# A change to a kernel

A Trainium2 kernel in raw Bass. Each change is traced through the code before it is run; then its result is given, and at the end why.

## The inputs

From the reference program:

~~~python
D_MODEL = 1024
BATCH = 1
SEQ = 256
DEPTH = 1
CHUNK = 64
N_MEM = 256
EPS = 1e-6
SB_HEADS = 8
SB_HEAD_DIM = 64
SB_WIDTH = SB_HEADS * SB_HEAD_DIM
SB_Q_BLOCK = 128
GDN_HEADS = 4
GDN_HEAD_DIM = 128
GDN_WIDTH = GDN_HEADS * GDN_HEAD_DIM
CONV_WIDTH = 4
X_HEADS = 4
X_HEAD_DIM = D_MODEL // X_HEADS
PEER_HEADS = 8
PEER_KEYS = 128
PEER_EXPERTS = PEER_KEYS * PEER_KEYS
PEER_TOPK = 16
PEER_QDIM = 256
PEER_TOKEN_BLOCK = 128
IN_SPLIT_SIZES = (SB_WIDTH, SB_WIDTH, SB_WIDTH, GDN_WIDTH, GDN_WIDTH, GDN_WIDTH, GDN_WIDTH,
                  GDN_HEADS, GDN_HEADS, D_MODEL, D_MODEL)
IN_COLS = 3 * SB_WIDTH + 4 * GDN_WIDTH + 2 * GDN_HEADS + 2 * D_MODEL
GLA_HEADS = 4
GLA_DK = 128
GLA_DV = 128
GLA_LOWRANK = 16
GLA_TAU = 16.0
GLA_QK = GLA_HEADS * GLA_DK
GLA_V = GLA_HEADS * GLA_DV
SGU_GROUPS = 4
SGU_GROUP_DIM = 128
SGU_BLOCK = 128
SGU_W = SGU_GROUPS * SGU_GROUP_DIM
PEER_DKEY = 256
PEER_NKEYS = 128
PEER_EXPERTS_2 = PEER_NKEYS * PEER_NKEYS
def setup_inputs(seed=0):
    out = dict(first_inputs(seed))
    for name, value in second_inputs(seed + 1).items():
        if name != "x":
            out[name + "_2"] = value
    return out
def setup_inputs(seed=0):
    import zlib
    import numpy as np
    out = dict(_drawn_inputs(seed))
    spreads = {}
    factors = {'g_cross': 3.327,
     'g_mem': 2.79,
     'gla_norm_g_2': 67.424,
     'sgu_ln_g_2': 154.462,
     'sgu_ln_b_2': 156.218,
     'sgu_b_2': 74.261,
     'g_peer': 3.065,
     'norm2_g_2': 21.175}
    for name, (base, spread) in spreads.items():
        noise = np.random.default_rng([zlib.crc32(name.encode()), seed]).standard_normal(out[name].shape)
        drawn = base * np.exp(spread * noise) if base else spread * noise
        out[name] = __import__('jax').numpy.asarray(drawn.astype(out[name].dtype))
    for name, factor in factors.items():
        out[name] = (out[name] * factor).astype(out[name].dtype)
    return out
~~~

## The kernel

This version passes the check below. Parts that the changes do not touch are left out, as marked.

~~~python
import numpy as np
import concourse.bass as bass
from concourse import mybir
from contextlib import ExitStack
F32 = mybir.dt.float32
F32R = mybir.dt.float32r
U32 = mybir.dt.uint32
ALU = mybir.AluOpType
ACT = mybir.ActivationFunctionType
AX = mybir.AxisListType
D = 1024
WR = 4
UR = 8
FD = 384
# ... lines 15 to 21 stand in the diff
EPS = 1e-6
NEG = -1e30
# ... lines 24 to 58 left out
    def up(self, *step):
        self.count += self.by
        self.values[step] = self.count
        return self.handle, self.by
    def at(self, *step):
        return self.handle, self.values.get(step, 1) if Signal.counting else self.values[step]
# ... lines 65 to 72 left out
    def take(self, use, *freed):
        n = self.n
        self.n += 1
        self.turn[use] = n
        self.freed.append(freed)
        old = self.freed[n - len(self.places)] if n >= len(self.places) else ()
        return self.place(use), [s.at(*step) for s, *step in old]
    def index(self, use):
        return (self.turn.get(use, 0) if Signal.counting else self.turn[use]) % len(self.places)
    def place(self, use):
        return self.places[self.index(use)]
# ... lines 84 to 86 left out
        beat = next(s, None)
# ... lines 88 to 91 left out
        beat = next(first[2], None)
# ... lines 93 to 97 left out
    def wait_ge(self, *a):
        return self
    def then_inc(self, *a):
        return self
# ... lines 102 to 105 left out
    max = max_index = match_replace = dma_start = indirect_dma_start = matmul
def P1(n):
# ... lines 108 to 127 stand in the diff
        with ExitStack() as early:
            se = lambda name: early.enter_context(nc.sbuf_tensor(name, [128, 2048], F32R))
# ... lines 130 to 134 left out
        BIG = sb("big_sb", [128, 32768])
# ... lines 136 to 139 left out
        NT = sb("nt_sb", [128, 4096])
# ... lines 141 to 153 left out
        GATE = sb("gate_sb", [128, 2, 128])
        H = sb("h_sb", [128, 128])
# ... lines 156 to 159 left out
        banks = [NP[:, 0:512], NP[:, 512:1024]] + [ctx.enter_context(nc.psum_tensor(f"bank{i}", [128, 512], F32)) for i in range(2, 8)]
        cm = lambda i: CST[:, i * 128:(i + 1) * 128]
# ... lines 162 to 167 stand in the diff
        hcol = lambda c, h: c[:, h:h + 1]
        f32 = lambda ap: ap.bitcast(F32)
# ... lines 170 to 172 left out
        def small(n, *name):
            if name not in columns:
                columns[name] = sum(c[1] for c in columns.values()), n
# ... lines 176 to 193 left out
        SQ = [r4(ROW[:, 0:512]), r4(R[:, 4096:4608])]
        SK = r4(R[:, 4608:5632])
# ... lines 196 to 208 left out
        GM = BIG[:, :].rearrange("p (b c t) -> p b c t", b=2, c=128)
# ... lines 210 to 219 left out
        GLU = {1: ACT.Gelu, 2: ACT.Gelu_apprx_tanh}
# ... lines 221 to 225 left out
        HB = [NT[:, o:o + 512].rearrange("p (c t) -> p c t", c=4) for o in (1024, 1536, 3072, 3584)]
# ... lines 227 to 235 left out
        (norm_a, norm_v, norm_g, norm_p, split_a, split_v, split_g, proj_p, proj_a, conv_v, conv_a, beta_a, beta_v,
         gdn_p, gdn_a, gdn_v, gdn_g, stick_p, stick_a, stick_v, mix_p, mix_v, mix_a, mem_a, mem_v, cross_p, cross_a, cross_v,
         row_p, row_a, sel_p, sel_a, sel_v, dot_v, dot_a, dot_g, dense_p, dense_a, dense_v, gate_p, gate_a, gate_v, val_p, val_a, val_v, low_v, fin_v,
# ... lines 239 to 248 left out
        ring_a, ring_b, ring_c, ring_m = Ring(banks[2:4]), Ring(banks[4:6]), Ring(banks[6:8]), Ring(banks[0:2])
# ... lines 250 to 264 left out
        def sync_program(e):
# ... lines 266 to 282 left out
            def weights():
# ... lines 284 to 286 left out
                def up(t, half_, beats):
                    for n in range(2):
                        yield beats[n]
                        chunk(("up", 1, t, half_, n), UP[1, half_] + n, (mix_p, "up", 1, t, half_, n))
# ... lines 291 to 344 left out
                def up(t, h, n):
                    chunk(("up", 2, t, h, n), UP[2, h] + n, (mix_p, "up", 2, t, h, n))
# ... lines 347 to 372 left out
            def rows():
# ... lines 374 to 376 left out
                yield T_VAL[1][0] + 10
                e.wait_ge(*gate_p.at("mm", 1, 0, 31))
# ... lines 379 to 387 left out
                e.wait_ge(*low_v.at("sum", 1))
# ... lines 389 to 392 left out
                yield T_VAL[2][0] + 10
                e.wait_ge(*gate_p.at("mm", 2, 0, 31))
                e.dma_start(ROW[0:1, :], a["rows"][R_FINAL2:R_FINAL2 + 1, :]).then_inc(*row_in.up("final", 2))
# ... lines 396 to 402 stand in the diff
                        e.wait_ge(*proj_p.at("gbt"))
                    else:
                        e.wait_ge(*sel_p.at("s", 1, (n - 2) // 8, (n - 2) % 8 // 2))
                    e.dma_start(SUB[:, n % 2, :], a["subk1"][h]).then_inc(*sub_in[n % 2].up(t, h))
            def dense(l):
                for c in range(128):
                    yield dense_beat(l, c - DR) + 0.2
                    if c == 0:
                        e.wait_ge(*proj_p.at("mm", ("mv", 3) if l == 1 else ("in2", 15)))
                    if c >= DR:
                        e.wait_ge(*dense_p.at("c", l, c - DR))
                    e.dma_start(UT[:, c % DR, :], a[f"ut{l}"][c]).then_inc(*ut_in[c % DR].up(l, c))
# ... lines 415 to 421 stand in the diff
                        e.wait_ge(*(dense_v.at("w", l, 31) if s < 4 else dense_p.at("c", l, 127)))
                    else:
# ... lines 424 to 426 left out
            def store():
                for t in range(2):
                    yield T_VAL[2][0] + T_VAL[2][1] * LAST[t] + 10
# ... lines 430 to 433 left out
            in_turn(first(), weights(), weights2(), rows(), subkeys(), dense(1), values(1), dense(2), values(2), store())
            for t in range(2):
                e.wait_ge(*out_in[t].at(1))
        def tensor_program(e):
            def take(ring, use, *done):
                bank, free = ring.take(use, *done)
                for f in free:
                    e.wait_ge(*f)
                return bank
# ... lines 443 to 452 left out
            def cols(use, beat):
                yield beat
                bk = take(ring_a, use, (proj_a, "ev", use))
# ... lines 456 to 462 left out
                i.then_inc(*proj_p.up("mm", use))
            def rows2(use, beat):
                yield beat
                bk = take(ring_a, use, (proj_a, "ev", use))
# ... lines 467 to 473 left out
                i.then_inc(*proj_p.up("mm", use))
# ... lines 475 to 480 left out
            def norm_x():
                yield 8
                e.wait_ge(*ident_in.at("all"))
                for t in range(2):
                    yield from transposed(ring_a, ("x",), t, XS[:, t, :], ((8, 9), (14, 15))[t], "xs", norm_v)
# ... lines 486 to 518 left out
            def gdn(t):
# ... lines 520 to 543 left out
                e.wait_ge(*gdn_v.at(t, "gm"))
# ... lines 545 to 658 left out
            def up(l, t, half_, src, beats, ready):
                for n in range(2):
                    use = ("up", l, t, half_, n)
                    w, landed = weight(use)
                    for c in range(4):
                        yield beats[n] + 0.85 * c
                        if c == 0:
                            bk = take(ring_a, use, (mix_v, "up", l, t, half_, n))
                            if n == 0:
                                for r in ready:
                                    e.wait_ge(*r)
                            e.wait_ge(*landed)
                        for k in range(4):
                            i = e.matmul(hs(bk, c), w[:, k * 512 + c * 128:k * 512 + (c + 1) * 128], src[:, k * 128:(k + 1) * 128],
                                         start=k == 0, stop=k == 3)
                    i.then_inc(*mix_p.up(*use))
# ... lines 675 to 688 left out
            def cross(t):
                s = s2 = LATER * t
                yield from transposed(ring_a, ("cross",), t, XB[t], (231.8 + s, 233.6 + s), "xs", norm_v)
                for n in range(2):
                    bk = None
                    for m in range(2):
                        for c in range(2):
                            yield 235.6 + s + 6.8 * n + 3.4 * m + 1.7 * c
                            use = ("cq", 1, t, 2 * n + m)
                            if m == 0 and c == 0:
                                bk = take(ring_a, ("cq", t, n), (cross_a, "q", t, n))
# ... lines 700 to 707 left out
                for n in range(2):
                    yield 251.8 + s + 1.9 * n
                    bk = take(ring_a, ("score", t, n), (cross_a, "exp", t, 2 * n + 1))
# ... lines 711 to 717 left out
                for n in range(2):
                    yield 266.1 + s2 + 1.8 * n
                    bk = take(ring_a, ("pt", t, n), (cross_a, "pt", t, n))
# ... lines 721 to 724 left out
                for n in range(2):
                    yield 269.4 + s2 + 2.3 * n
                    bk = take(ring_a, ("o", t, n), (cross_a, "o", t, n))
# ... lines 728 to 736 left out
            def mixer1(t):
                if t == 0:
                    yield from up(1, 0, 0, OSB[0], (169.4, 172.8), [stick_a.at("out", 0, 1)])
                    yield from up(1, 0, 1, OG[0], (176.2, 179.6), [gdn_v.at(0, "og")])
                    yield from square(("sq", 1), 0, 213, mix_v.at("mg", 1, 0, 1))
                else:
                    yield from up(1, 1, 0, OSB[1], (290, 293.4), [stick_a.at("out", 1, 1)])
                    yield from up(1, 1, 1, OG[1], (297, 300.4), [gdn_v.at(1, "og")])
                    yield from square(("sq", 1), 1, 304, mix_v.at("mg", 1, 1, 1))
                yield from cross(t)
            def mixer2(t):
                s = 46 * t
                yield from up(2, t, 0, Y2[t][:, 0:512], (1201 + s, 1204.4 + s), [gla_v.at(t, "ya")])
                yield from up(2, t, 1, Y2[t][:, 512:1024], (1208 + s, 1211.5 + s), [sgu_v.at(t, "yb")])
                yield from square(("sq", 2), t, 1217 + s, mix_v.at("mg", 2, t, 1))
            def peer_norm(l, t):
# ... lines 753 to 762 stand in the diff
                    if h == 0:
                        e.wait_ge(*norm_a.at("tab", "peer", l, t, 1))
                    w, landed = weight(use)
                    e.wait_ge(*landed)
                    for c in range(2):
                        for k in range(8):
# ... lines 769 to 777 stand in the diff
                        sp = h % 2 if l == 1 else 0
                        if l == 1:
                            e.wait_ge(*sub_in[sp].at(t, h))
                        elif t == 0 and h == 0:
                            e.wait_ge(*subk2_in.at("all"))
                        for c in range(2):
# ... lines 784 to 790 stand in the diff
                    i = e.transpose(hs(bk, w), EF[:, t, w, :], ident)
                i.then_inc(*gate_p.up("et", l, t))
            def dense(l):
                for c in range(128):
                    yield dense_beat(l, c)
                    if c % 4 == 0:
                        bk = take(ring_b, ("h", l, c // 4), (dense_a, "h", l, c // 4))
                        if c == 0:
                            e.wait_ge(*norm_a.at("tab", "peer", l, 1, 1))
                    e.wait_ge(*ut_in[c % DR].at(l, c))
                    for k in range(8):
                        i = e.matmul(hs(bk, c % 4), UT[:, c % DR, k * 128:(k + 1) * 128], TN[1][:, k, :], start=k == 0, stop=k == 7)
                    i.then_inc(*dense_p.up("c", l, c))
            def gates(l, t):
                T, dt = T_GATE[l, t]
                ab = gate_places(t)
                yield T - 2
                bk = take(ring_c, ("at", l, t), (gate_a, "at", l, t))
                if t:
                    e.wait_ge(*sel_v.at("gf", l, 1, 3))
                else:
                    e.wait_ge(*dot_v.at("mu", l, 7))
                e.transpose(bk[:, 0:128], GATE[:, 1, :] if t else H[:, :], ident).then_inc(*gate_p.up("at", l, t))
# ... lines 814 to 820 stand in the diff
                    i.then_inc(*gate_p.up("mm", l, t, j))
            def values(l):
                for s, (c, ts) in enumerate(STEPS):
# ... lines 824 to 826 left out
                    if s == 0:
                        yield T_VAL[l][0]
                        for x in range(2):
                            take(ring_b, ("sums", l, x), (fin_v, "fin", l, 1, 1))
                    for part, (x, y) in enumerate(((gh, VH), (gl, VH), (gh, VL))):
                        yield T_VAL[l][0] + T_VAL[l][1] * s + 0.6 * part
# ... lines 833 to 850 left out
            def keys():
                bks = [None] * 4
                for t in range(2):
                    for n in range(4):
                        yield ((1051.5, 1055, 1073, 1076.4), (1084, 1087.4, 1090.8, 1094.2))[t][n]
                        if t == 0:
                            bks[n] = take(ring_a if n < 2 else ring_b, ("kv", n), (kv_a, n, 1))
# ... lines 858 to 869 left out
            def proj2():
                yield 1098
                bk = take(ring_a, ("alr",), (proj_a, "alr"))
# ... lines 873 to 939 left out
        def scalar_program(e):
            def act(out, in_, func, scale=1.0, bias=0.0, **kw):
                return e.activation(out, in_, func, bias=bias, scale=scale, **kw)
            def copy(out, in_, scale=1.0):
                return act(out, in_, ACT.Copy, scale)
# ... lines 945 to 997 left out
            def proj():
                for n in range(22):
# ... lines 1000 to 1002 left out
                    e.wait_ge(*proj_p.at("mm", use))
# ... lines 1004 to 1030 left out
            def betas():
                yield 30
                e.wait_ge(*proj_p.at("gb"))
                copy(SUB[0:8, 1, :], ring_a.place(("gb",))[0:8, 0:256]).then_inc(*proj_a.up("gb0"))
                yield 33
                e.wait_ge(*proj_p.at("gbt"))
                copy(gb, ring_a.place(("gb",))[:, 256:272]).then_inc(*proj_a.up("gb"))
# ... lines 1038 to 1048 left out
            def memory_hi():
                yield 173.3
                e.wait_ge(*proj_p.at("mm", ("in", 21)))
# ... lines 1052 to 1054 left out
            def memory():
                for use, b in [(("mk", n), 190 + 5.7 * n) for n in range(3)] + [(("mv", n), 206 + 7 * n) for n in range(2)] + [
# ... lines 1057 to 1059 left out
                    e.wait_ge(*proj_p.at("mm", use))
# ... lines 1061 to 1175 left out
            def mixer1(t):
# ... lines 1177 to 1184 left out
                for n in range(2):
# ... lines 1186 to 1189 left out
                    copy(half(XB[t], n), ring_a.place(("cq", t, n))[:, :]).then_inc(*cross_a.up("q", t, n))
                for h in range(4):
# ... lines 1192 to 1196 left out
                    act(PP[t][:, h, :], ring_a.place(("score", t, n))[:, j * 256:(j + 1) * 256], ACT.Exp, 1.0 / 16, small(4, "mx", t)[:, h:h + 1],
                        accum_out=small(4, "sum", t)[:, h:h + 1]).then_inc(*cross_a.up("exp", t, h))
                for n in range(2):
                    yield 266.8 + s2 + 1.8 * n
                    e.wait_ge(*cross_p.at("pt", t, n))
                    copy(PT[t][:, 4 * n:4 * n + 4, :], r4(ring_a.place(("pt", t, n))[:, :])).then_inc(*cross_a.up("pt", t, n))
                for n in range(2):
                    yield 271.4 + s2 + 2 * n
                    e.wait_ge(*cross_p.at("o", t, n))
                    copy(half(TA, n), ring_a.place(("o", t, n))[:, :]).then_inc(*cross_a.up("o", t, n))
            def peer_norm(l, t):
                b = {(1, 0): 282, (1, 1): 282 + LATER, (2, 0): 1225, (2, 1): 1271}[l, t]
                yield from squares(("peer", l, t), X[:, t, :], (b, b + 6.8), x_added(mix_v, *(("co", 1) if l == 1 else ("sq", 2)), t))
                for h in range(2):
                    yield b + 10.8 + 0.8 * h
                    e.wait_ge(*norm_p.at("peer", l, t, h))
                    if l == 2 and t == 0:
                        e.wait_ge(*mix_p.at("up", 2, 0, 1, 1))
                    copy(TN[t][:, 4 * h:4 * h + 4, :], r4(ring_a.place(("peer", l, t, h))[:, :])).then_inc(*norm_a.up("tab", "peer", l, t, h))
                if t == 0:
                    yield b + 13
                    for h in range(2):
# ... lines 1219 to 1227 stand in the diff
                    elif l == 2:
# ... lines 1229 to 1237 stand in the diff
                        act(GATE[:, t, j * 32 + h * 16:j * 32 + (h + 1) * 16], F[:, 192 + 16 * h:208 + 16 * h], ACT.Exp,
                            bias=F[:, 224 + h:225 + h], accum_out=F[:, 226 + h:227 + h]).then_inc(*sel_a.up("ge", l, t, j, h))
            def experts(l):
                T, dt = T_DOT[l]
                for k in range(128):
                    yield T + dt * k + 3
                    g = UB[k % UR]
                    if pooled(k):
                        e.wait_ge(*dot_g.at("dot", l, k))
                        act(g, g, ACT.Copy, accum_out=H[:, k:k + 1]).then_inc(*dot_a.up("dot", l, k))
                    if k % 16 == 15:
                        hb = H[:, k - 15:k + 1]
                        e.wait_ge(*dot_v.at("dot", l, k - 1 if pooled(k) else k))
# ... lines 1251 to 1269 stand in the diff
                yield T - 1.7
                e.wait_ge(*gate_p.at("et", l, t))
                copy(EF[:, t, :, :], c2(ring_c.place(("et", l, t))[:, 0:256])).then_inc(*gate_a.up("et", l, t))
                yield T - 1.5
# ... lines 1274 to 1286 stand in the diff
                    e.wait_ge(*gate_v.at("eq", l, t, j))
                    for n in range(4):
# ... lines 1289 to 1297 stand in the diff
                    b, n = s % 2, len(ts)
                    yield T_VAL[l][0] + T_VAL[l][1] * s - (5 if s < 3 else 2)
# ... lines 1300 to 1303 left out
                    elif s == 0:
                        e.wait_ge(*dense_p.at("c", l, 127))
                    copy(VH[:, b, :], VSL[vslot(s)]).then_inc(*val_a.up("vh", l, s))
                    yield T_VAL[l][0] + T_VAL[l][1] * s - (1 if s else 0.5)
                    if s == 0:
                        e.wait_ge(*dense_v.at("w", l, 31))
                        e.wait_ge(*gate_v.at("eq", l, 0, 31))
                    if s > 1:
                        e.wait_ge(*val_p.at("p2", l, s - 2))
                    gs = GM[:, ts[0]:ts[-1] + 1, c, :]
                    copy(GH[:, b, 0:n * 128].rearrange("p (a t) -> p a t", a=n), gs).then_inc(*val_a.up("gh", l, s))
            def final(l, t):
                b = T_VAL[l][0] + T_VAL[l][1] * LAST[t] + 4.5
                yield from squares(("fin", l, t), X[:, t, :], (b, b + 0.4), [([] if t else [low_v.at("sum", l)]) + [fin_v.at("fin", l, t, 0)], [fin_v.at("fin", l, t, 1)]])
# ... lines 1318 to 1322 left out
            def keys():
                for t in range(2):
                    for n in range(4):
                        yield ((1055, 1058.5, 1076.5, 1080), (1087.5, 1091, 1094.3, 1097.7))[t][n]
                        dst = (K2 if n < 2 else V2)[t][:, n % 2 * 256:n % 2 * 256 + 256]
                        bk = (ring_a if n < 2 else ring_b).place(("kv", n))
                        e.wait_ge(*kv_p.at("kv", n, t))
                        copy(dst, bk[:, t * 256:(t + 1) * 256]).then_inc(*kv_a.up(n, t))
            def proj2():
# ... lines 1332 to 1334 left out
                copy(ALR[0:16, :], ring_a.place(("alr",))[0:16, 0:256]).then_inc(*proj_a.up("alr"))
                for n in range(16):
                    use = ("in2", n)
                    yield 1107 + 5 * n if n < 2 else 1123 + 6.6 * (n - 2) if n < 8 else 1164 + 5.4 * (n - 8)
                    bk = ring_a.place(use)
                    e.wait_ge(*proj_p.at("mm", use))
                    for t in range(2):
                        if n < 2:
                            i = act(SV2[t][:, n * 256:(n + 1) * 256], bk[:, t * 256:(t + 1) * 256], ACT.Gelu_apprx_tanh)
                        elif n < 8:
# ... lines 1345 to 1399 left out
        def vector_program(e):
            def tt(out, x, y, op):
                return e.tensor_tensor(out, x, y, op)
# ... lines 1403 to 1421 left out
            def gained(step, dst, ring, gain, beats):
                for h in range(2):
# ... lines 1424 to 1426 left out
                    tt(dst[:, 4 * h:4 * h + 4, :], r4(ring.place((*step, h))[:, :]), g, ALU.mult).then_inc(*norm_v.up("tab", *step, h))
# ... lines 1428 to 1509 left out
            def gdn(t):
# ... lines 1511 to 1537 left out
                i.then_inc(*gdn_v.up(t, "gm"))
                yield at(77)
                e.wait_ge(*gdn_a.at(t, "e1"))
                tt(r4(s1), r4(s1), cm4(C_L), ALU.mult).then_inc(*gdn_v.up(t, "e1"))
                yield at(77.6)
                e.wait_ge(*gdn_a.at(t, "e2"))
                tt(r4(s5), r4(s5), cm4(C_UI), ALU.mult).then_inc(*gdn_v.up(t, "e2"))
# ... lines 1545 to 1557 left out
                tt(r4(s2), r4(s1), cm4(C_M1), ALU.mult).then_inc(*gdn_v.up(t, "t0"))
                yield at(84.9)
                e.wait_ge(*gdn_v.at(t, "t0"))
                stt(r4(s2), r4(s2), -1.0, cm4(C_ID), ALU.mult, ALU.add).then_inc(*gdn_v.up(t, "to", 0))
                yield at(85.5)
                e.wait_ge(*gdn_a.at(t, "ev"))
                tt(r4(s4), r4(bank("at")[:, :]), cm4(C_M1T), ALU.mult).then_inc(*gdn_v.up(t, "x0"))
                yield at(86.3)
                e.wait_ge(*gdn_v.at(t, "x0"))
                stt(r4(s4), r4(s4), -1.0, cm4(C_ID), ALU.mult, ALU.add).then_inc(*gdn_v.up(t, "xo", 0))
                for lv in range(1, 7):
# ... lines 1569 to 1571 left out
                    tt(r4(s0), r4(bank("p", lv)[:, :]), cm4(C_M1 + lv), ALU.mult).then_inc(*gdn_v.up(t, "po", lv))
# ... lines 1573 to 1607 left out
            def stick(t):
                ring = ring_c
                for grp in range(2):
                    for kb in range(t, -1, -1):
                        s, z = SPB[t][kb], ZC[t][kb]
                        if kb == t:
# ... lines 1614 to 1620 left out
                            tt(r4(z), r4(ring.place(("stick", t, "s", grp, kb))[:, :]), cm4(C_NEG), ALU.add).then_inc(*stick_v.up("z", t, grp, kb))
# ... lines 1622 to 1628 left out
            def up(l, t, half_, gates_, beats):
                for n in range(2):
                    yield beats[n]
                    use = ("up", l, t, half_, n)
                    gslice = half(gates_, n)
                    bk = ring_a.place(use)
                    e.wait_ge(*mix_p.at(*use))
                    if half_ == 0:
                        if n == 0:
                            e.wait_ge(*(mix_a.at("sg", t) if l == 1 else proj_a.at("ev", ("in2", 15))))
                        tt(half(TA, n), bk[:, :], gslice, ALU.mult).then_inc(*mix_v.up("up", l, t, 0, n))
                    else:
                        tt(gslice, bk[:, :], gslice, ALU.mult).then_inc(*mix_v.up("up", l, t, 1, n))
                        e.wait_ge(*mix_v.now())
                        tt(half(TA, n), half(TA, n), gslice, ALU.add).then_inc(*mix_v.up("mg", l, t, n))
            def square(key, t, beats):
                for n in range(2):
                    yield beats[n]
                    e.wait_ge(*mix_p.at(*key, t, 2 * n + 1))
                    tt(half(X[:, t, :], n), half(X[:, t, :], n), ring_a.place((*key, t, "out", n))[:, :], ALU.add).then_inc(*mix_v.up(*key, t, n))
            def mixer1(t):
# ... lines 1650 to 1655 left out
                yield from gained(("cross", t), ta3, ring_a, V_GCROSS, (232.3 + s, 235 + s))
                mx, sm, rc = small(4, "mx", t), small(4, "sum", t), small(4, "rc", t)
                for n in range(2):
# ... lines 1659 to 1661 left out
                    e.tensor_reduce(m, ring_a.place(("score", t, n))[:, :].rearrange("p (a b) -> p a b", a=2), axis=AX.X, op=ALU.max).then_inc(
# ... lines 1663 to 1672 left out
            def mixer2(t):
                s = 46 * t
                yield from up(2, t, 0, GA2[t][0], (1205 + s, 1209 + s))
                yield from up(2, t, 1, GA2[t][1], (1212 + s, 1216 + s))
                yield from square(("sq", 2), t, (1224.3 + s, 1231.7 + s))
# ... lines 1678 to 1685 left out
            def peer_norm(l, t):
                b = {(1, 0): 288.6, (1, 1): 288.6 + LATER, (2, 0): 1232, (2, 1): 1278}[l, t]
                yield from mean(("peer", l, t), (b, b + 0.8))
                yield from weighted("peer", l, t, N[:, t, :], (b + 2.4, b + 3))
            def final(l, t):
                b = T_VAL[l][0] + T_VAL[l][1] * LAST[t] + 5
# ... lines 1692 to 1704 stand in the diff
                    BV, nb, sm, rc, e8 = F[:, 192:224], F[:, 224:226], F[:, 226:228], F[:, 228:230], abf[:, 32:64]
                    first, rest = [lambda x, v, o=o: x[:, 16 * v + o:16 * v + o + 8] for o in (0, 8)]
                    ef = EF[:, t, :, j * 32:(j + 1) * 32]
                    SS = ring_c.place(("s", l, t, j))
                    at = lambda *s: sel_v.at(*s, l, t, j)
                    up_ = lambda *s: sel_v.up(*s, l, t, j)
# ... lines 1711 to 1722 left out
                    i.then_inc(*sel_v.up("x1", l, t, j))
# ... lines 1724 to 1756 left out
                    ts(nb, BV.rearrange("p (h k) -> p h k", h=2)[:, :, 0], -1.0, ALU.mult).then_inc(*sel_v.up("nb", l, t, j))
# ... lines 1758 to 1781 left out
                    if t == 0:
                        yield beat(43)
                        e.wait_ge(*at("er"))
                        stt(IDX[:, j * 32:(j + 1) * 32], ef[:, 0, :], 128.0, ef[:, 1, :], ALU.mult, ALU.add).then_inc(*sel_v.up("ix", l, 0, j))
                    yield beat(45)
                    gt = GATE[:, t, j * 32:(j + 1) * 32].rearrange("p (h k) -> p h k", h=2)
# ... lines 1788 to 1790 left out
                    tt(gt, gt, rc.unsqueeze(2).broadcast_to([128, 2, 16]), ALU.mult).then_inc(*sel_v.up("gf", l, t, j))
            def experts(l):
                T, dt = T_DOT[l]
                for k in range(128):
                    g = UB[k % UR]
                    yield T + dt * k
                    if not pooled(k):
                        if k == 0:
                            e.wait_ge(*norm_a.at("np", l, 1))
                        e.wait_ge(*u_in[k % UR].at(l, k))
                        e.tensor_tensor_reduce(g, g, NP[:, :], 1.0, 0.0, ALU.mult, ALU.add, H[:, k:k + 1]).then_inc(*dot_v.up("dot", l, k))
                    if k % 16 == 15:
                        yield T + dt * k + 6
                        hb = H[:, k - 15:k + 1]
                        e.wait_ge(*dot_a.at("act", l, k // 16))
                        e.wait_ge(*sel_v.at("gf", l, 0, k // 32))
                        tt(hb, hb, GATE[:, 0, k - 15:k + 1], ALU.mult).then_inc(*dot_v.up("mu", l, k // 16))
            def gates(l, t):
# ... lines 1809 to 1821 stand in the diff
                    if j == 0:
                        e.wait_ge(*gate_a.at("et", l, t))
                    if j >= len(ab):
                        e.wait_ge(*gate_p.at("mm", l, t, j - len(ab)))
                    elif j == 0:
                        e.wait_ge(*(gate_p.at("mm", l, 1, 31) if t == 0 else proj_p.at("mm", ("mv", 3) if l == 1 else ("in2", 15))))
                    tt(place.rearrange("p (w j c) -> p w j c", w=2, j=4), io.unsqueeze(1).unsqueeze(1).broadcast_to([128, 2, 4, 128]),
                       EF[:, t, :, 4 * j:4 * j + 4].unsqueeze(3).broadcast_to([128, 2, 4, 128]), ALU.is_equal).then_inc(*gate_v.up("eq", l, t, j))
                    if t and j > 2:
                        yield T + dt * j + 0.5
# ... lines 1832 to 1848 stand in the diff
                    dst = X[:, 0, 0:FD] if n % 2 == 0 else LSUM
                    if n == 1:
                        e.wait_ge(*sel_p.at("s", l, 1, 3))
                    if n > 1:
                        e.wait_ge(*low_v.at(l, n - 2))
                    e.wait_ge(*low_in[n % 3].at(l, n))
                    if n == 1:
                        ts(dst, LSL[n % 3], H[:, n:n + 1], ALU.mult).then_inc(*low_v.up(l, n))
                    else:
                        stt(dst, LSL[n % 3], H[:, n:n + 1], dst, ALU.mult, ALU.add).then_inc(*low_v.up(l, n))
                yield low_beat(l, 128) + 6
                e.wait_ge(*low_v.now())
                tt(X[:, 0, 0:FD], X[:, 0, 0:FD], LSUM, ALU.add).then_inc(*low_v.up("sum", l))
            def values(l):
                for s, (c, ts_) in enumerate(STEPS):
                    b, n = s % 2, len(ts_)
                    yield T_VAL[l][0] + T_VAL[l][1] * s - 0.4
                    gs = GM[:, ts_[0]:ts_[-1] + 1, c, :]
# ... lines 1867 to 1869 left out
                    yield T_VAL[l][0] + T_VAL[l][1] * s
                    tt(VL[:, b, :], VSL[vslot(s)], f32(VH[:, b, :]), ALU.subtract).then_inc(*val_v.up("vl", l, s))
            def sums_out(l, t):
                for m, (n0, n1) in enumerate(MM[t]):
                    yield T_VAL[l][0] + T_VAL[l][1] * LAST[t] + 3.2 + 0.5 * m
# ... lines 1875 to 1877 left out
            def norm_2():
# ... lines 1879 to 1883 left out
                tt(r4(SWT), r4(SWT), cm4(C_SG), ALU.mult).then_inc(*sgu_v.up("mask"))
# ... lines 1885 to 1890 left out
            def gla(t):
# ... lines 1892 to 1894 left out
                dec, ss, f = small(8, "dec", t), small(4, "gss", t), small(4, "gf", t)
# ... lines 1896 to 1931 left out
                tt(r4(RT[t]), r4(RT[t]), vec(V_GLA, 4).unsqueeze(2).broadcast_to([128, 4, 128]), ALU.mult).then_inc(*gla_v.up(t, "rg"))
# ... lines 1933 to 1936 left out
            def sgu(t):
# ... lines 1938 to 1945 left out
                e.tensor_reduce(sm, SV2[t], axis=AX.X, op=ALU.add).then_inc(*sgu_v.up(t, "sum"))
# ... lines 1947 to 1964 left out
                else:
                    e.wait_ge(*gla_v.at(1, "kd"))
                tt(Y2[t][:, 512:1024], ring_c.place(("sgu", t))[:, :], SUT[t], ALU.mult).then_inc(*sgu_v.up(t, "yb"))
            in_turn(norm_x(), splits(), norm_mem(), conv(), betas(), gdn(0), stick(0), mixer1(0), memory_lo(), stick(1), gdn(1), peer_norm(1, 0),
                    experts(1), select(1, 0), mixer1(1), peer_norm(1, 1), select(1, 1), gates(1, 1), dense(1), gates(1, 0), lows(1),
                    values(1), sums_out(1, 0), sums_out(1, 1), final(1, 0), final(1, 1), norm_2(), gla(0), sgu(0), gla(1), sgu(1),
                    mixer2(0), mixer2(1), peer_norm(2, 0), experts(2), select(2, 0), peer_norm(2, 1), select(2, 1), gates(2, 1), dense(2), gates(2, 0),
                    lows(2), values(2), sums_out(2, 0), sums_out(2, 1), final(2, 0), final(2, 1))
        def gpsimd_program(e):
            def root(out, x, n):
                return e.tensor_tensor(out, x, vec(V_MHALF) if n == 1 else vec(V_MHALF).broadcast_to([128, n]), ALU.pow)
# ... lines 1976 to 2014 left out
            def rows(l):
                T, dt = T_GATHER[l]
                for k in range(128):
                    yield T + dt * k
                    if k % 32 == 0:
                        e.wait_ge(*sel_v.at("ix", l, 0, k // 32))
                    if k == 0:
                        e.wait_ge(*proj_p.at("mm", ("mv", 3) if l == 1 else ("in2", 15)))
                    if k >= UR:
                        e.wait_ge(*(dot_a if pooled(k - UR) else dot_v).at("dot", l, k - UR))
                    gather(UB[k % UR], a[f"u{l}"], k).then_inc(*u_in[k % UR].up(l, k))
            def dots(l):
                T, dt = T_GATHER[l]
                for k in range(1, 128, POOLDOT):
                    yield T + dt * (k + 6) + 0.9
# ... lines 2030 to 2033 left out
            def lows(l):
                for n in range(128):
                    yield low_beat(l, n)
                    if n == 0:
                        e.wait_ge(*dot_v.at("mu", l, 7))
                    if n >= 3:
                        e.wait_ge(*low_v.at(l, n - 3))
                    gather(LSL[n % 3], a[f"vl{l}"], n).then_inc(*low_in[n % 3].up(l, n))
            def gla(t):
                yield 1141.4 + 50 * t
                e.wait_ge(*gla_v.at(t, "f"))
                root(small(4, "gf", t), small(4, "gf", t), 4).then_inc(*gla_g.up(t))
# ... lines 2046 to 2138 left out
~~~

## The check

Each version is built for the chip and then run in the instruction-level simulator with its race detector on. The run must end, and the outputs must be finite and agree with the reference within bounds. A version can fail by a data race, a semaphore race, a deadlock, NaN or inf, wrong values, a read of memory that it has not written, or a refusal by the build. The simulator fills memory that was never written with NaN and refuses most reads of bytes that still belong to an earlier tile.

## Change 1, to the kernel above

~~~diff
--- before.py
+++ after.py
@@ -15,7 +15,6 @@
 VD = D - FD
 DR = 4
 TAIL = 8
-BEFORE = 60
 POOLDOT = 3
 P_NORM2, P_STICK1, P_GDN1 = -1, 6, 4
 P_TILE1 = ((0, 0), (1, 0))
@@ -108,20 +107,27 @@
     return 20 + 6.8 * n
 def gdn_beat(t, x):
     return x if t == 0 else 160 + (x - 65) * 1.25
-T_SEL = {(1, 0): 298, (1, 1): 438, (2, 0): 1239, (2, 1): 1380}
+T_SEL = {(1, 0): (298, 34), (1, 1): (432, 23), (2, 0): (1239, 34), (2, 1): (1374, 23)}
 T_GATHER = {1: (328, 1.9), 2: (1268, 2.0)}
 T_DOT = {1: (336, 1.9), 2: (1276, 2.0)}
-T_DENSE = {1: 396, 2: 1290}
-T_GATE = {(1, 0): (650, 2.0), (1, 1): (580, 2.0), (2, 0): (1595, 2.0), (2, 1): (1525, 2.0)}
+T_DENSE = {1: (396, 1.95), 2: (1290, 1.98)}
+T_GATE = {(1, 0): (598, 1.7), (1, 1): (540, 1.7), (2, 0): (1545, 1.7), (2, 1): (1484, 1.7)}
 T_VAL = {1: (768, 2.1), 2: (1713, 2.4)}
-T_LOW = {1: (615, 2.3), 2: (1560, 2.3)}
-LOWS = 42
+T_LOW = {1: (600, 2.3), 2: (1547, 2.3)}
+LOWS = 24
 LATER = 91
 def dense_beat(l, c):
-    g = T_GATE[l, 1][0]
-    return T_DENSE[l] + (g - T_DENSE[l]) / BEFORE * c if c < BEFORE else g + 2 + 2.7 * (c - BEFORE) if c < BEFORE + 24 else g + 68 + 1.8 * (c - BEFORE - 24)
+    return T_DENSE[l][0] + T_DENSE[l][1] * c
+def dense_act(l, n):
+    return dense_beat(l, 4 * n + 3) + 1
+def gate_out(l, t, j):
+    return T_GATE[l, t][0] + T_GATE[l, t][1] * (j + 1) + 1.4
+def groups_before(l, j):
+    return sum(dense_act(l, n) < gate_out(l, 1, j) for n in range(32))
+def gates_before(l, n):
+    return sum(gate_out(l, 1, j) < dense_act(l, n) for j in range(32))
 def low_beat(l, n):
-    return T_LOW[l][0] + T_LOW[l][1] * n if n < LOWS else T_VAL[l][0] + T_VAL[l][1] * 1.1 * (n - LOWS)
+    return T_LOW[l][0] + T_LOW[l][1] * n if n < LOWS else T_VAL[l][0] + T_VAL[l][1] * (n - LOWS)
 def build(nc, a):
     with ExitStack() as ctx:
         sb = lambda name, shape, dt=F32: ctx.enter_context(nc.sbuf_tensor(name, shape, dt))
@@ -162,6 +168,7 @@
         cm4 = lambda i: cm(i).unsqueeze(1).broadcast_to([128, 4, 128])
         vec = lambda i, n=1: VEC[:, i:i + n]
         r4 = lambda ap: ap.rearrange("p (a b) -> p a b", a=4)
+        by_chunk = lambda ap: ap.rearrange("p (n c) -> p c n", n=4)
         c2 = lambda ap: ap.rearrange("p (c t) -> p c t", c=2)
         k8 = lambda ap: ap.rearrange("p (k t) -> p k t", k=8)
         hs = lambda ap, h: ap[:, h * 128:(h + 1) * 128]
@@ -396,7 +403,7 @@
             def subkeys():
                 for n in range(16):
                     t, h = n // 8, n % 8
-                    yield 120 if n < 2 else T_SEL[1, t] + 34 * (h // 2 - 1) + 6 if h > 1 else 400 + 15 * h
+                    yield 120 if n < 2 else T_SEL[1, t][0] + T_SEL[1, t][1] * (h // 2 - 1) + 6 if h > 1 else 400 + 15 * h
                     if n == 0:
                         e.wait_ge(*split_v.at("wsm", 1))
                     elif n == 1:
@@ -415,7 +422,7 @@
             def values(l):
                 table = a[f"v{l}"]
                 for s, (c, ts) in enumerate(STEPS):
-                    yield dense_beat(l, 120 if s < 2 else 128) + 0.1 * s if s < 5 else T_VAL[l][0] + T_VAL[l][1] * (s - 4)
+                    yield dense_beat(l, 120 if s < 2 else 129) + 0.1 * s if s < 5 else T_VAL[l][0] + T_VAL[l][1] * (s - 4)
                     if s < 2:
                         e.wait_ge(*gate_p.at("mm", l, 0, 31))
                     elif s < 5:
@@ -753,10 +760,10 @@
                 b = {(1, 0): 292, (1, 1): 292 + LATER, (2, 0): 1234, (2, 1): 1280}[l, t]
                 yield from transposed(ring_a, ("peer", l), t, N[:, t, :], (b, b + 1), "n3", norm_a)
             def queries(l, t):
-                T = T_SEL[l, t]
+                T, dj = T_SEL[l, t]
                 for h in range(8):
                     j = h // 2
-                    yield (T - 4 if j == 0 else T + 34 * j - 24) + 4 * (h % 2)
+                    yield (T - 4 if j == 0 else T + dj * (j - 0.7)) + 4 * (h % 2)
                     use = ("q", l, t, h)
                     if h % 2 == 0:
                         bk = take(ring_c, ("q", l, t, j), (sel_a, "qt", l, t, j))
@@ -769,9 +776,9 @@
                             i = e.matmul(hs(bk, 2 * (h % 2) + c), w[:, k * 256 + c * 128:k * 256 + (c + 1) * 128], TN[t][:, k, :], start=k == 0, stop=k == 7)
                     i.then_inc(*sel_p.up(*use))
             def scores(l, t):
-                T = T_SEL[l, t]
+                T, dj = T_SEL[l, t]
                 for j in range(4):
-                    yield T + 5 if j == 0 else T + 34 * j - 4
+                    yield T + 5 if j == 0 else T + dj * j - 4
                     bk = take(ring_c, ("s", l, t, j), (sel_v, "x1", l, t, j))
                     e.wait_ge(*sel_a.at("qt", l, t, j))
                     for h in (2 * j, 2 * j + 1):
@@ -784,7 +791,7 @@
                             i = e.matmul(hs(bk, 2 * c + h % 2), hs(SW, 2 * (h % 2) + c), SUB[:, sp, c * 128:(c + 1) * 128], start=True, stop=True)
                     i.then_inc(*sel_p.up("s", l, t, j))
             def experts(l, t):
-                yield T_SEL[l, t] + 142 if t else T_GATE[l, t][0] - 6
+                yield T_GATE[l, 1][0] - 5 if t else T_GATE[l, t][0] - 6
                 bk = take(ring_c, ("et", l, t), (gate_a, "et", l, t))
                 e.wait_ge(*sel_v.at("er", l, t, 3))
                 for w in range(2):
@@ -814,7 +821,7 @@
                 for j in range(32):
                     yield T + dt * j + 2
                     place = ab[j % len(ab)]
-                    bk = take(ring_a, ("gm", l, t, j), (gate_v if t else gate_a, "gm", l, t, j))
+                    bk = take(ring_a, ("gm", l, t, j), (gate_v if t and groups_before(l, j) else gate_a, "gm", l, t, j))
                     e.wait_ge(*gate_a.at("sc", l, t, j))
                     for n in range(4):
                         i = e.matmul(hs(bk, n), hs(place, n), hs(place, 4 + n), start=True, stop=True)
@@ -1219,9 +1226,9 @@
                         e.wait_ge(*norm_v.at("n3", "peer", l, 0, h))
                         copy(half(NP, h), half(N[:, 0, :], h)).then_inc(*norm_a.up("np", l, h))
             def queries(l, t):
-                T = T_SEL[l, t]
+                T, dj = T_SEL[l, t]
                 for j in range(4):
-                    yield T + 4 if j == 0 else T + 34 * j - 5
+                    yield T + 4 if j == 0 else T + dj * j - 5
                     e.wait_ge(*sel_p.at("q", l, t, 2 * j + 1))
                     if j or t:
                         e.wait_ge(*sel_p.at("s", l, *((t, j - 1) if j else (0, 3))))
@@ -1229,9 +1236,9 @@
                         e.wait_ge(*sgu_p.at(1))
                     copy(SW[:, 0:512], ring_c.place(("q", l, t, j))[:, :]).then_inc(*sel_a.up("qt", l, t, j))
             def softmax(l, t):
-                T = T_SEL[l, t]
+                T, dj = T_SEL[l, t]
                 for j in range(4):
-                    yield T + 34 * j + 23
+                    yield T + dj * j + 23
                     F = SV[:, j % 2, :]
                     e.wait_ge(*sel_v.at("nb", l, t, j))
                     for h in range(2):
@@ -1251,19 +1258,22 @@
                         e.wait_ge(*dot_a.now())
                         act(hb, hb, GLU[l]).then_inc(*dot_a.up("act", l, k // 16))
             def dense(l):
+                spare = 0
                 for n in range(32):
-                    late = 4 * n - BEFORE
-                    yield max(dense_beat(l, 4 * n + 3) + 1, T_GATE[l, 1][0] + 66 if late >= 16 else 0)
+                    done = 4 * gates_before(l, n)
+                    yield dense_act(l, n)
                     e.wait_ge(*dense_p.at("c", l, 4 * n + 3))
                     bk = r4(ring_b.place(("h", l, n))[:, :])
-                    if late < 0:
-                        act(GM[:, 1, 4 * n:4 * n + 4, :], bk, GLU[l]).then_inc(*dense_a.up("h", l, n))
-                    else:
-                        if late >= 16:
+                    if done:
+                        if spare >= 4:
                             e.wait_ge(*dense_v.at("w", l, n - 4))
-                        elif late == 8:
+                        elif spare == 2:
                             e.wait_ge(*sel_p.at("q", l, 0, 7))
-                        act(HB[late // 4 % 4], bk, GLU[l]).then_inc(*dense_a.up("h", l, n))
+                        i = act(HB[n % 4][:, :, 0:done], bk[:, :, 0:done], GLU[l])
+                        spare += 1
+                    if done < 128:
+                        i = act(GM[:, 1, 4 * n:4 * n + 4, done:128], bk[:, :, done:128], GLU[l])
+                    i.then_inc(*dense_a.up("h", l, n))
             def gates(l, t):
                 T, dt = T_GATE[l, t]
                 ab = gate_places(t)
@@ -1274,13 +1284,13 @@
                 e.wait_ge(*gate_p.at("at", l, t))
                 copy(GATE[:, t, :], ring_c.place(("at", l, t))[:, 0:128]).then_inc(*gate_a.up("at", l, t))
                 e.wait_ge(*gate_a.now())
-                gm = GM[:, t, :, :].rearrange("p c t -> p t c")
-                first_ = BEFORE if t else 0
                 def place_out(j):
+                    first_ = 4 * groups_before(l, j) if t else 0
                     if j == 0:
                         e.wait_ge(*sel_p.at("q", l, 1, 7))
-                    e.wait_ge(*gate_p.at("mm", l, t, j))
-                    copy(gm[:, 4 * j:4 * j + 4, first_:128], r4(ring_a.place(("gm", l, t, j))[:, :])[:, :, first_:128]).then_inc(*gate_a.up("gm", l, t, j))
+                    if first_ < 128:
+                        e.wait_ge(*gate_p.at("mm", l, t, j))
+                        copy(GM[:, t, first_:128, 4 * j:4 * j + 4], by_chunk(ring_a.place(("gm", l, t, j))[:, :])[:, first_:128, :]).then_inc(*gate_a.up("gm", l, t, j))
                 for j in range(32):
                     yield T + dt * j + 1
                     place = ab[j % len(ab)]
@@ -1289,9 +1299,9 @@
                         i = copy(hs(place, n), hs(place, n), GATE[:, t, 4 * j + n:4 * j + n + 1])
                     i.then_inc(*gate_a.up("sc", l, t, j))
                     if j:
-                        yield T + dt * j + 1.4
+                        yield gate_out(l, t, j - 1)
                         place_out(j - 1)
-                yield T + dt * 32 + 0.8
+                yield gate_out(l, t, 31)
                 place_out(31)
             def values(l):
                 for s, (c, ts) in enumerate(STEPS):
@@ -1692,13 +1702,13 @@
                 yield from mean(("fin", l, t), (b, b + 0.8))
                 yield from weighted("fin", l, t, X[:, t, :], (b + 2.4, b + 3))
             def select(l, t):
-                T = T_SEL[l, t]
+                T, dj = T_SEL[l, t]
                 S2 = SW[:, 512:1024]
                 CD, CD2 = [SW[:, 1024 + 272 * i:1296 + 272 * i].rearrange("p (h c) -> p h c", h=2) for i in range(2)]
                 OH = SW[:, 1568:2080].bitcast(mybir.dt.bfloat16).rearrange("p (v k a) -> p v k a", v=4, a=16)
                 ii, pos, row_, low3 = SU[:, 0:64], SU[:, 64:96], SU[:, 96:128], SU[:, 128:160]
                 for j in range(4):
-                    beat = lambda n: T + 34 * j + 6.5 + 0.5 * n
+                    beat = lambda n: T + dj * j + 6.5 + 0.5 * n
                     F = SV[:, j % 2, :]
                     vv, iif, abf = F[:, 0:64], F[:, 64:128], F[:, 128:192]
                     v4 = vv.rearrange("p (c h a) -> p c h a", c=2, h=2)
@@ -1809,13 +1819,13 @@
                 T, dt = T_GATE[l, t]
                 ab = gate_places(t)
                 io = cm(C_IOTA)
-                gm = GM[:, 1, :, :].rearrange("p c t -> p t c")
                 def weigh(j):
-                    if j == 0:
-                        e.wait_ge(*dense_a.at("h", l, BEFORE // 4 - 1))
-                    e.wait_ge(*gate_a.at("gm", l, 1, j))
-                    x = gm[:, 4 * j:4 * j + 4, 0:BEFORE]
-                    tt(x, r4(ring_a.place(("gm", l, 1, j))[:, :])[:, :, 0:BEFORE], x, ALU.mult).then_inc(*gate_v.up("gm", l, 1, j))
+                    done = groups_before(l, j)
+                    if done:
+                        e.wait_ge(*dense_a.at("h", l, done - 1))
+                        e.wait_ge(*(gate_a.at("gm", l, 1, j) if done < 32 else gate_p.at("mm", l, 1, j)))
+                        x = GM[:, 1, 0:4 * done, 4 * j:4 * j + 4]
+                        tt(x, by_chunk(ring_a.place(("gm", l, 1, j))[:, :])[:, 0:4 * done, :], x, ALU.mult).then_inc(*gate_v.up("gm", l, 1, j))
                 for j in range(32):
                     yield T + dt * j
                     place = ab[j % len(ab)]
@@ -1832,17 +1842,17 @@
                         weigh(j - 3)
                 if t:
                     for j in range(29, 32):
-                        yield T + dt * 31 + (1, 1.8, 2.9)[j - 29]
+                        yield T + dt * (j + 3) + 0.5
                         weigh(j)
             def dense(l):
-                for n in range(BEFORE // 4, 32):
-                    late = 4 * n - BEFORE
-                    yield max(dense_beat(l, 4 * n + 3) + 1.8, T_GATE[l, 1][0] + 65.5)
-                    if late == 0:
-                        e.wait_ge(*gate_a.at("gm", l, 1, 31))
-                    e.wait_ge(*dense_a.at("h", l, n))
-                    x = GM[:, 1, 4 * n:4 * n + 4, :]
-                    tt(x, x, HB[late // 4 % 4], ALU.mult).then_inc(*dense_v.up("w", l, n))
+                for n in range(32):
+                    done = gates_before(l, n)
+                    yield dense_act(l, n) + 2.5
+                    if done:
+                        e.wait_ge(*gate_a.at("gm", l, 1, done - 1))
+                        e.wait_ge(*dense_a.at("h", l, n))
+                        x = GM[:, 1, 4 * n:4 * n + 4, 0:4 * done]
+                        tt(x, x, HB[n % 4][:, :, 0:4 * done], ALU.mult).then_inc(*dense_v.up("w", l, n))
             def lows(l):
                 for n in range(128):
                     yield low_beat(l, n) + 6
~~~

### Trace

1. The hunks in order.
 - Constants: `BEFORE` removed; `T_SEL` becomes (start, step) pairs, with t=1 on step 23; `T_DENSE` becomes linear; `T_GATE` and `T_LOW` move earlier; `LOWS` is 24. New helpers are `dense_act`, `gate_out`, `groups_before` and `gates_before`.
 - `by_chunk` view of a ring_a bank.
 - Sync: beats of `subkeys`, and of `values` (129 instead of 128).
 - Tensor: beats of `queries`, `scores`, `experts`; who frees the `("gm", ...)` bank.
 - Scalar: beats of `queries` and `softmax`; `dense` split between HB and GM; `place_out` with a varying `first_`.
 - Vector: `select` beats, `weigh`, `dense` with a varying split.

2. Split arithmetic, l=1. `dense_act(1,n)` = 402.85 + 7.8n and `gate_out(1,1,j)` = 543.1 + 1.7j. `groups_before` is 18 at j=0 and 25 at j=31. `gates_before` is 0 at n=17, 1 at n=18, 28 at n=24 and 32 from n=25. For l=2, 1296.94 + 7.92n against 1487.1 + 1.7j: 25 groups at j=0, and the first nonzero `gates_before` is 5, at n=25.

3. Is every GM element both gated and activated once? If group n precedes gate j, scalar writes the activation into `GM[:, 1, 4n.., done:128]`, which includes tokens 4j.., and `weigh` multiplies the bank in. Otherwise `place_out` writes the gate to chunks `first_:128`, the activation goes to HB, and vector `dense` multiplies tokens `0:4*done`. Both predicates are strict comparisons of the same numbers and no equality occurs near the boundary, so the two cases are complementary. Shapes agree: [128, 4*done, 4] in `weigh`, [128, 4, done] for HB.

4. Can the bank of `("gm", l, 1, j)` be freed too early? `groups_before` is at least 18, so gate_v frees it. Vector waits `gate_a.at("gm", l, 1, j)` before reading, so the scalar read of that bank is finished, with no collision between ScalarE and VectorE. This closes.

5. HB slots: are they protected? For n=18, `HB[2]` is written at spare 0, while the wait on `sel_p.at("q", l, 0, 7)` stands at spare 2. HB[2] lies at columns 3072 up, which that wait used to guard. Scalar `queries(1,0)` with j=3 already did `e.wait_ge(*sel_p.at("q", l, t, 2 * j + 1))`, the same event, at beat 298+102-5 = 395, and n=18 is at 543.25. For l=2 it is 1336 against 1502.9 for n=26. Scalar's own earlier wait closes this. Later reuse waits `dense_v.at("w", l, n - 4)`, which exists because spare >= 4 means group n-4 also had `done`.

6. GM chunks from 60 on are now written by scalar `dense` before `place_out(0)` and its wait on `("q", l, 1, 7)`. For l=1, n=15 is at 519.85 and scalar `queries(1,1)` j=3 at 432+69-5 = 496, so that event has been awaited. For l=2, n=15 is at 1415.74 and that wait is at 1374+64 = 1438, so groups 15 to 17 precede it. Whether query weights lie in those bytes of BIG is in lines left out; only a possible fault.

7. Selection at step 23. Tensor order at t=1: q0 (428, 432), s0 (437), q1 (438.9, 442.9), s1 (451). Scalar qt1 at 450 waits q3 and s0, both before s1. softmax 0 at 455 waits nb of j=0, which needs only s0. No cycle. For `("et", 1, 1)` tensor is now at 535 and `("at")` at 538, with the scalar evacuations in the same order, 538.3 and 538.5.

8. The sync queue against the new dense beats. In `dense(l)` sync yields `dense_beat(l, c - DR) + 0.2` and DR is 4. For l=1, c=124 goes at 396 + 1.95*120 + 0.2 = 630.2, and c=125, 126, 127 at 632.15, 634.1, 636.05. In `values(1)`, s=0 yields `dense_beat(1, 120)` = 630.0 and s=1 yields 630.1. Both then do `e.wait_ge(*gate_p.at("mm", l, 0, 31))`. Both streams are merged by beat in sync's one `in_turn`, so that wait stands in front of the `ut_in` loads of c=124 to 127.

9. When does tensor produce `("mm", 1, 0, 31)`? `yield T + dt * j + 2` with (598, 1.7) gives 598 + 52.7 + 2 = 652.7. Tensor's dense c=124 is at 396 + 241.8 = 637.8 and has `e.wait_ge(*ut_in[c % DR].at(l, c))` before its matmuls. At 637.8 tensor has issued gates (1,0) only up to j=22 (637.4); j=23 is at 639.1. So the chain is: tensor waits at c=124 for `ut_in[0]`, whose load sits in sync behind the wait on gate_p of j=31, whose matmul sits in tensor behind c=124.

10. Does another engine issue that load or that increment? The UT load is only in sync's `dense`, the increment `gate_p.up("mm", l, t, j)` only in tensor's `gates`. Slot c=124 reuses UT slot 0 last filled for c=120, so its count cannot already be met. The cycle stands.

11. Did the former beats avoid it? There `dense_beat(1,120)` = 580+68+1.8*36 = 712.8, the matmul j=31 was at 650+62+2 = 714, and dense c=124 at 720. The matmul preceded c=124, so sync's wait could be met. The new linear beats invert that order. For l=2, `values` s=0 is at 1527.6, c=124 at 1535.52 and gate matmul 31 at 1545+54.7 = 1599.7: the same cycle, wider.

12. The `lows` tail: the last sum for l=1 is at 768+2.1*104+6 = 992.4. Scalar `final(1,0)` waits for it, at a beat that rests on `LAST`, which is left out. Not needed for the verdict.

13. Weighing. The split algebra, the bank hand-over and the HB slots hold. The possible fault at GM for l=2 comes only in the second layer. The cycle of steps 8 to 10 is in layer 1 and follows from queue order on every schedule: sync and tensor should block each other near c=124, and the run should not end.

Verdict before the run: it deadlocks (chance of passing: 4 in 100).

### Result

The version deadlocked.

~~~text
DeadlockException: Deadlock detected!
simulate(): machine quiescent with 49 timeline(s) still parked — deadlock:
  core 0 I-16312: parked on SemWait { wait: SyncWait { sync_type: semaphore, id: 185, ant_name: Some("ut_in0"), wait_mode: sem_ge_imm, wait_value: Some(512), wait_reg: None }, receive_overhead_ns: 29 }
  core 0 I-2135: parked on SemWait { wait: SyncWait { sync_type: semaphore, id: 145, ant_name: Some("low_v"), wait_mode: sem_ge_imm, wait_value: Some(18), wait_reg: None }, receive_overhead_ns: 8 }
  core 0 I-4818: parked on SemWait { wait: SyncWait { sync_type: semaphore, id: 139, ant_name: Some("gate_p"), wait_mode: sem_ge_imm, wait_value: Some(60), wait_reg: None }, receive_overhead_ns: 8 }
[cut]
~~~

## Trying a fix

Steps 8 to 10 found it: `ut_in0` at 512, 16 per load, is slot 0's 32nd load, c=124 of layer 1. `gate_p` 60 is gate matmul 23, behind it in tensor. Further entries are cut. Sync's first two `values` beats must follow the c=127 load, in both layers.

~~~diff
--- before.py
+++ after.py
@@ -423,5 +423,5 @@
                 table = a[f"v{l}"]
                 for s, (c, ts) in enumerate(STEPS):
-                    yield dense_beat(l, 120 if s < 2 else 129) + 0.1 * s if s < 5 else T_VAL[l][0] + T_VAL[l][1] * (s - 4)
+                    yield dense_beat(l, 129) + 0.1 * s if s < 5 else T_VAL[l][0] + T_VAL[l][1] * (s - 4)
                     if s < 2:
                         e.wait_ge(*gate_p.at("mm", l, 0, 31))
~~~

Sync issues c=127 at 636.05 in layer 1 and 1533.74 in layer 2; the moved waits stand at 647.55 and 1545.42. Tensor can then pass c=124 and reach gate matmul 31, so the cycle opens. Order among the value loads stays. The remaining risk is step 6: layer 2 writes GM chunks from 60 before awaiting its last query, and weights may lie there. The run had not reached that layer, so passing is only moderately likely. Chance of passing: 64 in 100.

The patched version failed with a data race.

~~~text
RaceCondition: Single-core race (core 0)
READ(big_sb) without proper synchronization with prior op WRITE(big_sb) which is Activation instruction #671, but this READ is only synchronized with Activation instructions through #670.
Prior Instruction I-4870 : ACT Activation wait:S[gate_p]>=67 out=[dt.float32@big_sb_set+120:[[32768, 128], [128, 128], [1, 4]]] in=[dt.float32@bank3_set:[[512, 128], [1, 128], [128, 4]], 0, 1, 0] func=ActivationFunctionType.Copy  update:S[gate_a]++1
Current Instruction I-4878 : ACT Activation wait:S[gate_v]>=96 out=[dt.float32r@g_hi_set:[[512, 128], [1, 256]]] in=[dt.float32@big_sb_set+8192:[[32768, 128], [16384, 2], [1, 128]], 0, 1, 0] func=ActivationFunctionType.Copy  update:S[val_a]++1
~~~

### A second try, on top of the first

The first fault is gone; another that it hid now shows. ScalarE's `GH` copy reads `big_sb` while its own earlier `place_out(30)` of tile 0 is unordered: offset 120 is token 4*30, and `gate_p` 67 is 37+30. The copy waits only for `dense_v` "w" 31 and `gate_v` "eq" 31 (96). Formerly scalar's dense group 31 came after the gates, so "w" 31 implied the finished copies. The new `T_DENSE` and `T_GATE` put "w" 31 at 647.15 and `place_out` 30 and 31 at 652.1 and 653.8. "eq" 31 at 650.7 precedes both. A wait for `gate_a` "gm" of tile 0, group 31, covers every earlier gate copy in both layers. VectorE's residual likely follows `val_a` "gh".

~~~diff
--- before.py
+++ after.py
@@ -1319,4 +1319,5 @@
                         e.wait_ge(*dense_v.at("w", l, 31))
                         e.wait_ge(*gate_v.at("eq", l, 0, 31))
+                        e.wait_ge(*gate_a.at("gm", l, 0, 31))
                     if s > 1:
                         e.wait_ge(*val_p.at("p2", l, s - 2))
~~~

The awaited increment is scalar's own, issued at 653.8 in layer 1 and 1600.8 in layer 2, before the copies at 767.5 and 1712.5, so the wait can be met. Activations finish in order, so groups 30 and 31 are both covered. No memory is added. What remains is layer 2: the early GM writes of step 6, and any left-out wait that relied on dense being last. Chance of passing: 66 in 100.

The patched version passed the check.

The run confirms that both patches together pass, in both layers; the version was not run on a chip. They cure both faults. The first gives up the earlier beat of value loads 0 and 1, which had to wait for gate matmul 31 anyway. The second adds one wait, which the copy needs. That `VectorE`'s residual follows `val_a` "gh" remains a guess at left-out lines.

## Why change 1 failed

Two rules decide the case. Sync issues its merged queue in order, so a wait that cannot yet be met holds every load behind it; before the change the awaited matmul preceded the consumer of those loads. The Trainium skill, on DMA, says that a DMA's semaphore wait is served on the issuing sequencer before dispatch, and its page on hangs names unsatisfiable waits as a cause. A chip would therefore hang too (not run).

The second fault rests on another rule: queue order on one engine is not completion, so a read of bytes that the same engine wrote needs a wait or an explicit drain. The Trainium skill reports stale same-engine reads on VectorE; for ScalarE's copies here the race detector's message is the evidence. Scalar's `values` had that protection only at second hand, through `dense_v` "w" 31 after the last dense group. Once the dense groups finish before the last tile-0 gate copies, that wait no longer covers those copies, and they need a wait that does.

The trace in hindsight. The forecast of a deadlock was right, by the real cause, and steps 8 to 10 decided it. The trace did not look at the second fault: step 11 compared the former order of dense c=124 and gate matmul 31 on tensor, but no step asked which waits in scalar's `values` had leaned on the last dense group coming after the gate copies.

Step 6 left a doubt over early `GM` writes in layer 2, resting on left-out lines. The patched version leaves those writes as they were and passed, so the simulator found no race there. Step 11's layer 2 cycle was not reached in the first run, since layer 1 stops first; the first patch moves the wait in both layers. Step 12's `LAST` was left out and was not needed. The hand-over and slot findings of steps 3 to 5 concern lines that the patches do not touch.

To carry over. When beats that merge several streams into one in-order queue are changed, place each wait against the loads queued behind it, and check that the awaited instruction does not itself stand, directly or through further waits, behind a consumer of those loads. Then check, for each wait that covered other work only because its event came after that work, whether it still does.
